# A change to a kernel

A Trainium2 kernel in Tile. Each change is traced through the code before it is run; then its result is given, and at the end why.

## The inputs

From the reference program:

~~~python
D_MODEL = 1024
BATCH = 1
SEQ = 128
DEPTH = 2
DEC_BATCH = 1
DEC_SEQ = 512
PAST_LEN = 128
GRID_W = 64
N_MIXERS = 4
GROUP_WIDTH = D_MODEL // N_MIXERS
HEAD_DIM = 64
N_HEADS = GROUP_WIDTH // HEAD_DIM
WIN_KV_HEADS = 2
WIN_GROUPS = N_HEADS // WIN_KV_HEADS
WINDOW = 128
WIN_BLOCK = 128
Q_BLOCK = 128
DIFF_DIM = HEAD_DIM // 2
REC_CHUNK = 16
FFN_HIDDEN = ((8 * D_MODEL // 3 + 255) // 256) * 256
ROPE_BASE = 10000.0
EPS = 1e-6
MASK_VALUE = -1e30
SPLIT_SIZES = ((GROUP_WIDTH,) * 4
               + (GROUP_WIDTH, WIN_KV_HEADS * HEAD_DIM, WIN_KV_HEADS * HEAD_DIM)
               + (GROUP_WIDTH,) * 3
               + (GROUP_WIDTH,) * 5)
IN_WIDTH = sum(SPLIT_SIZES)
SPLIT_POINTS = tuple(int(s) for s in np.cumsum(SPLIT_SIZES)[:-1])
kernel_name = 'hybrid_prefix_diffusion_step'
F32 = jnp.float32
~~~

The reference program's inputs, by name, type and shape:

~~~text
x_prompt: float32 [1, 128, 1024]
x_sample: float32 [1, 512, 1024]
state_ret: float32 [1, 2, 2, 4, 64, 64]
cache_win_k: float32 [1, 2, 2, 128, 64]
cache_win_v: float32 [1, 2, 2, 128, 64]
cache_diff_k: float32 [1, 2, 4, 2, 128, 32]
cache_diff_v: float32 [1, 2, 4, 128, 64]
state_hgrn: float32 [1, 2, 2, 4, 64, 64]
c: float32 [1, 1024]
c_ctx: float32 [1024]
norm1_g: float32 [2, 1024]
norm2_g: float32 [2, 1024]
w_ada: float32 [2, 1024, 6144]
b_ada: float32 [2, 6144]
w_in: float32 [2, 1024, 3584]
ret_decay: float32 [2, 2, 4]
ret_norm_g: float32 [2, 256]
win_q_norm: float32 [2, 64]
win_k_norm: float32 [2, 64]
win_sink: float32 [2, 4]
diff_q_norm: float32 [2, 32]
diff_k_norm: float32 [2, 32]
diff_lambda: float32 [2, 4, 32]
diff_norm_g: float32 [2, 256]
hgrn_lb_logits: float32 [2, 2, 256]
hgrn_norm_g: float32 [2, 256]
w_out: float32 [2, 1024, 1024]
w_ffn_in: float32 [2, 1024, 5632]
w_ffn_out: float32 [2, 2816, 1024]
~~~

## The kernel

This version passes the check below. Parts that the changes do not touch are left out, as marked.

~~~python
# ... lines 1 to 5 stand in the diff
from concourse import mybir
from concourse._compat import with_exitstack
F32 = mybir.dt.float32
F32R = mybir.dt.float32r
U8 = mybir.dt.uint8
AF = mybir.ActivationFunctionType
ALU = mybir.AluOpType
AX = mybir.AxisListType
P = 128
DM = 1024
KT = DM // P
DEPTH = 2
CTX = 128
LAT = 512
TOK = CTX + LAT
HALF = TOK // 2
HD = 64
# ... lines 23 to 27 left out
MIXERS = dict(H0="0A", H1="1B", R0="2C", R1="3D", D0="4E", D1="5F", W="6G")
# ... lines 29 to 35 left out
OUT_ORDER = (6, 7, 0, 1, 4, 5, 2, 3)
OUT_K = (HGR0, HGR0 + 1, RET0, RET0 + 1, DIF0, DIF0 + 1, WIN0, WIN0 + 1)
TABLE = {AF.Exp: "natural_log_exp_and_others", AF.Ln: "natural_log_exp_and_others",
         AF.Silu: "silu_and_others", AF.Sigmoid: "sigmoid_and_others"}
HID_TAGS = (("h_qg", 1), ("h_kk", 1), ("h_PR", 1), ("h_XY", 1), ("land", 2), ("land", 2), ("st", 4), ("st", 4))
SLOTS = dict(h_qg=1, h_PR=1, h_kk=1, h_XY=1, h_at=1, vraw=1, vtok=3, h_QK=2, O=1, land=2, st=4, kst=2, tz=2, vc=3,
             hT=0, n_sq=2, diag=3, mH=0, mR=0, g1=0, mD=0, x0=1, x1=1, x2=1, x3=1, x4=1, x5=1, x6=1, x7=1)
IN_TILES = dict(H0=(18, 20, 22, 24, 26), H1=(19, 21, 23, 25, 27), R0=(0, 2, 4, 6), R1=(1, 3, 5, 7),
                D0=(12, 14, 16), D1=(13, 15, 17), W=(10, 11, 8, 9))
def in_order(l):
    left = {letters[0]: list(IN_TILES[m]) for m, letters in MIXERS.items()}
    return [left[c].pop(0) for c in SCHEDULE[l] if c in left]
class Weave:
    def __init__(self, slots):
        self.slots = dict(slots)
# ... lines 51 to 57 left out
    def give(self, **held):
        for t, n in held.items():
            self.slots[t] += n
# ... lines 61 to 67 left out
    def run(self, schedule, jobs):
        for name in schedule:
            if name in jobs:
                need, fn = jobs[name].pop(0)
                self.take(need)
                fn()
            else:
                self.step(name)
        assert not self.chains and not any(jobs.values()), (self.chains, jobs)
@with_exitstack
def hybrid_step(ctx: ExitStack, tc: tile.TileContext, i, o):
    nc = tc.nc
    PSUM = bass.MemoryType.PSUM
    cst = ctx.enter_context(tc.tile_pool(name="cst", bufs=1))
    lay = ctx.enter_context(tc.tile_pool(name="lay", bufs=1))
    big = ctx.enter_context(tc.tile_pool(name="big", bufs=1))
    wp = ctx.enter_context(tc.tile_pool(name="wp", bufs=3))
    dr = ctx.enter_context(tc.tile_pool(name="dr", bufs=1, space=bass.MemoryType.DRAM))
    wk = ctx.enter_context(tc.tile_pool(name="wk", bufs=1))
# ... lines 87 to 96 stand in the diff
        return t
    def ps_acc():
        return psp.tile([P, 512], F32, tag="acc", name="acc", bufs=2)
    def ps_s():
        return psp.tile([P, 2, 512], F32, tag="S", name="S", bufs=2)
    def ps_t():
        return psp.tile([P, 512], F32, tag="T", name="T", bufs=1)
    def ps_o():
        return psp.tile([P, 512], F32, tag="O", name="O", bufs=1)
    def pair(tag, bufs, dt=F32):
        return wk.tile([P, 2, TOK], dt, tag=tag, name=tag, bufs=bufs)
    def landing():
        t = wk.tile([P, TOK + KEYS], F32, tag="land", name="land", bufs=2)
        return t[:, 0:TOK], t[:, TOK:]
    def one(tag, bufs, cols=TOK, dt=F32):
        return wk.tile([P, cols], dt, tag=tag, name=tag, bufs=bufs)
    def t512(cols=LAT):
        return one("t512", 3, cols)
    def spare():
        return big.tile([P, 2, TOK], F32, tag="hT", name="hT", bufs=8)
# ... lines 117 to 135 stand in the diff
    cT = cst.tile([P, KT, 32], F32, name="cT")
    G.memset(cT, 0.0)
    craw = cst.tile([P, KT, 2], F32, name="craw")
    DMA.dma_start(out=craw, in_=i["cond"])
    act(cT[:, :, 0:2], craw, AF.Silu)
# ... lines 141 to 148 left out
    ident = load_const("ident", [P, P])
# ... lines 150 to 174 left out
    def raw_tile():
        return wp.tile([P, KT, P], F32, tag="raw", name="raw", bufs=2)
    def load_w(src, nk):
        raw = raw_tile()
        w = wp.tile([P, 2, KT, P], F32R, tag="w", name="w", bufs=3)
        DMA.dma_start(out=raw[:, 0:nk], in_=src)
        S.copy(w[:, 0, 0:nk], raw[:, 0:nk])
        G.tensor_tensor(out=w[:, 1, 0:nk], in0=raw[:, 0:nk], in1=r32(w[:, 0, 0:nk]), op=ALU.subtract)
        return w
    state = {"used": 0}
    def prefetch(n):
        while len(loaded) < min(len(queue), n):
            loaded.append(load_w(*queue[len(loaded)]))
    def next_w():
# ... lines 189 to 191 left out
        w, loaded[j] = loaded[j], None
        return w, queue[j][1]
    def dense_half(w, k0, xs_, evac, hf, ps):
# ... lines 195 to 203 stand in the diff
        big_ps = ps_s() if wide else None
        for hf in range(2):
            dense_half(w, 0, xs_[:nk], evac, hf, (big_ps[:, hf] if wide else ps_acc())[:, 0:HALF])
    def dense_by_half(xs_, evac, norm, x=None):
        ws = [next_w()[0] for _ in range(2)]
        for hf in range(2):
            for n in range(KT):
                dense_half(ws[n // 4], 2 * (n % 4), xs_, evac(n), hf, ps_acc()[:, 0:HALF])
                if norm:
                    norm.add(n, hf, x)
# ... lines 214 to 219 left out
                norm.shift(hf)
    biases = [None]
    def ada(l, r, mod, room, keep):
# ... lines 223 to 230 stand in the diff
        def step(k):
            if k == 0 and not keep:
                load(0)
# ... lines 234 to 237 left out
            raw = box.pop(k)
            if k == 0 and r == 1:
                biases[0] = load_lay(l, "b_ada", [P, 6, KT])
            if k == 0:
                box["sum"] = wk.tile([P, 256], F32, tag="ada", name="ada", bufs=1)
# ... lines 243 to 248 left out
            else:
# ... lines 250 to 253 left out
                else:
                    V.tensor_tensor(out=sb, in0=sb, in1=ps[:, 0:256], op=ALU.add)
            if k == KT - 1:
                if r == 2:
                    weave.give(g1=1)
                tr = t512()[:, 0:256]
                V.transpose(out=tr, in_=sb)
                V.tensor_tensor(out=mod[:, r], in0=tr.rearrange("p (b c) -> p b c", c=32)[:, :, 0:2],
                                in1=biases[0][:, r, :, None].to_broadcast([P, KT, 2]), op=ALU.add)
        return [lambda k=k: step(k) for k in range(KT)]
    def mod_scale(mod, r, g):
        sc = lay.tile([P, KT, 2], F32, tag=f"sc{r}", name=f"sc{r}", bufs=1)
# ... lines 266 to 291 stand in the diff
        S.activation(t, y, AF.Square, scale=math.sqrt(0.5 / n))
        V.scalar_tensor_tensor(out=t, in0=ps, scalar=EPS * n, in1=t, op0=ALU.add, op1=ALU.mult)
        V.scalar_tensor_tensor(out=y, in0=t, scalar=-1.5, in1=y, op0=ALU.add, op1=ALU.mult)
    def new_h():
        return [big.tile([P, 2, TOK], F32R, tag="hT", name="hT", bufs=8) for _ in range(KT)]
    class Norm:
        CUTS = ((0, 0, CTX), (1, CTX, HALF)), ((1, HALF, TOK),)
        def __init__(self, sc, mod, r_sh, hs):
            self.sc, self.mod, self.r_sh, self.hs = sc, mod, r_sh, hs
            self.sums = [None, None]
            self.count = [0, 0]
            self.y = [None, None]
        def add(self, k, hf, x):
            sl = slice(hf * HALF, (hf + 1) * HALF)
# ... lines 306 to 310 left out
            sq = t512()[:, 0:HALF] if j > 1 else a
# ... lines 312 to 322 left out
        def scale(self, hf, x):
            if hf == 0:
                self.ts = [pair("h_QK", 2) for _ in range(2)] + [pair("h_at", 1), pair("h_XY", 1)]
            for k in range(KT):
                for c, a, b in self.CUTS[hf]:
                    V.scalar_tensor_tensor(out=self.ts[k // 2][:, k % 2, a:b], in0=x[k][:, a:b],
                                           scalar=self.sc[:, k, c:c + 1],
                                           in1=self.y[hf][:, a - hf * HALF:b - hf * HALF],
                                           op0=ALU.mult, op1=ALU.mult)
        def shift(self, hf):
            for k in range(KT):
                h, t = self.hs[k], self.ts[k // 2][:, k % 2]
                for c, a, b in self.CUTS[hf]:
                    sh = self.mod[:, self.r_sh, k, c:c + 1]
                    S.activation(h[:, 0, a:b], t[:, a:b], AF.Identity, bias=sh)
# ... lines 338 to 351 stand in the diff
        V.tensor_tensor(out=m[:, 1], in0=ob, in1=r32(m[:, 0]), op=ALU.subtract)
        return m
    def to_tok(src):
# ... lines 355 to 362 stand in the diff
        half = 16 >> (ti // 2)
        sw = t512()
        V.stream_shuffle(sw, lat, mask=[p ^ half for p in range(32)])
        V.tensor_tensor(out=lat, in0=lat, in1=rope[:, ti], op=ALU.mult)
        G.tensor_tensor(out=sw, in0=sw, in1=rope[:, ti + 1], op=ALU.mult)
        G.tensor_tensor(out=lat, in0=lat, in1=sw, op=ALU.add)
    def parts(src, tag, bufs, cols):
        t = wk.tile([P, 2, cols], F32R, tag=tag, name=tag, bufs=bufs)
        S.copy(t[:, 0], src)
        G.tensor_tensor(out=t[:, 1], in0=src, in1=r32(t[:, 0]), op=ALU.subtract)
        return t
    def q_parts(src):
        return parts(src, "st", 4, TOK)
# ... lines 376 to 384 stand in the diff
        return t
    def dup(rows, times):
        return rows.unsqueeze(0).to_broadcast([times] + list(rows.shape))
    def copy_to(dst):
        return lambda hf, sl, ps: S.copy(dst[:, sl], ps)
    def silu_gate(g):
        t = one("n_sq", 2)
        act(t, g, AF.Sigmoid)
        G.tensor_tensor(out=g, in0=g, in1=t, op=ALU.mult)
    def hgrn(l, hp, lb, gain, ms):
# ... lines 395 to 397 left out
        jobs = [lambda j=j, d=d: in_tile(copy_to(d))
                for j, d in enumerate((q, PR[:, 0], PR[:, 1], vraw, gate))]
        return jobs, lambda: hgrn_chain(l, hp, qg, PR, vraw, lb, gain, ms)
    H_LAND = dict(h_qg=1, h_PR=1, vraw=1)
    def hgrn_chain(l, hp, qg, PR, vraw, lb, gain, ms):
        q, gate = qg[:, 0], qg[:, 1]
        yield dict(vtok=1, h_kk=1, h_XY=1, h_at=1)
        vtok = to_tok(vraw)
        weave.give(vraw=1)
# ... lines 407 to 409 left out
        yield dict(n_sq=1)
        silu_gate(gate)
        weave.give(n_sq=1)
        act(XY, PR, AF.Sigmoid)
        act(kk, PR, AF.Sigmoid, scale=-1.0)
        for d in range(2):
            lbv, omv = lb[:, d, hp, 0:1], lb[:, d, hp, 1:2]
            V.tensor_scalar(out=XY[:, d], in0=XY[:, d], scalar1=omv, scalar2=lbv, op0=ALU.mult, op1=ALU.add)
            V.tensor_scalar(out=kk[:, d], in0=kk[:, d], scalar1=omv, scalar2=None, op0=ALU.mult)
        V.tensor_scalar(out=PR, in0=XY, scalar1=1e-30, scalar2=LN_LO, op0=ALU.max, op1=ALU.min)
        V.tensor_scalar(out=XY, in0=XY, scalar1=LN_LO, scalar2=None, op0=ALU.max)
        act(XY, XY, AF.Ln)
        act(PR, PR, AF.Ln, scale=1.0 / LN_LO)
        V.tensor_tensor(out=PR, in0=PR, in1=XY, op=ALU.add)
        Pf, Rb = PR[:, 0], PR[:, 1]
        Xf, Yb = XY[:, 0], XY[:, 1]
        kF, kB = kk[:, 0], kk[:, 1]
        at = pair("h_at", 1).rearrange("p a (c t) -> p a c t", t=P)
        def scores(K, Q, li):
# ... lines 429 to 439 stand in the diff
                    for a in range(2):
                        V.copy_predicated(at[:, a, c0:c1], lmask[:, li, None, :].to_broadcast([P, n, P]),
                                          ps[:, a, 0:n * P].rearrange("p (n t) -> p n t", t=P))
        yield dict(h_QK=1)
        qk = pair("h_QK", 2)
        G.tensor_tensor(out=qk[:, 1], in0=kF, in1=kB, op=ALU.add)
        scores(qk[:, 1], q, None)
        weave.give(h_QK=1)
        for li, h in enumerate(LEVELS):
            yield dict(h_QK=1)
# ... lines 450 to 452 left out
            Q, K = qk[:, 0], qk[:, 1]
# ... lines 454 to 487 left out
        yield dict(h_QK=2)
        KE = pair("h_QK", 2)
        act(KE, XY, AF.Exp)
        V.tensor_tensor(out=KE, in0=KE, in1=kk, op=ALU.mult)
        QE = pair("h_QK", 2)
# ... lines 493 to 495 left out
        st = [dict(), dict()]
        for d in range(2):
            yield dict(O=1)
            s0 = wk.tile([P, HD], F32, tag=f"h_s{d}", name=f"h_s{d}", bufs=4)
            DMA.dma_start(out=s0, in_=i["s_hgrn"][l, d, hp])
            order = (1, 2, 3, 4) if d == 0 else (4, 3, 2, 1)
            st[d][order[0]] = s0
            for n_, c in enumerate((0,) + order[:3]):
# ... lines 504 to 507 left out
                pu = ps_o()
# ... lines 509 to 511 left out
                for a in range(2):
                    r = slice(64 * a, 64 * a + 64)
                    if c == 0:
                        S.copy(sn[r], pu[r, r])
                    else:
                        V.scalar_tensor_tensor(out=sn[r], in0=st[d][c][r], scalar=decv[r, d, c:c + 1], in1=pu[r, r],
                                               op0=ALU.mult, op1=ALU.add)
                if c == 0:
                    DMA.dma_start(out=o["s_hgrn"][l, d, hp], in_=sn)
                else:
                    st[d][order[n_]] = sn
            weave.give(O=1)
# ... lines 524 to 540 stand in the diff
        S.copy(ob[:, CTX:TOK], po_l)
        yield
        yield from finish_mix(ob, gain[:, hp:hp + 1], gate)
        weave.give(h_qg=1, h_PR=1, h_kk=1, h_XY=1, h_at=1, vtok=1)
        yield dict(hT=1)
        ms[HGR0 + hp] = split_mix(ob)
        weave.give(mH=1, **{f"x{HGR0 + hp}": 1})
    def retention(l, rp, ra, gain, ms):
        (q, k), gate, vraw = landing(), x_tile(R_GATE[rp]), one("vraw", 1)
        k = k[:, 0:TOK]
        jobs = [lambda: in_tile(copy_to(q)),
                lambda: in_tile(lambda hf, sl, ps: S.mul(k[:, sl], ps, HD ** -0.5)),
# ... lines 553 to 556 left out
    def ret_chain(l, rp, q, k, gate, vraw, ra, gain, ms):
        hr = [slice(64 * a, 64 * a + 64) for a in range(2)]
        apply_rope(k[:, CTX:TOK], 0)
        apply_rope(q[:, CTX:TOK], 0)
        yield dict(n_sq=1)
        silu_gate(gate)
        weave.give(n_sq=1)
        yield dict(vtok=1)
        vtok = to_tok(vraw)
        weave.give(vraw=1)
        yield dict(st=1, kst=1)
        K, Q = k_parts(k), q_parts(q)
        yield
        ps = ps_t()
        tp(ps[:, 0:P], k[:, 0:P], ident)
        kgs = []
        for d in range(2):
            kg = wk.tile([P, P], F32, tag="ktok", name="ktok", bufs=2)
            for a in range(2):
# ... lines 576 to 583 stand in the diff
        DMA.dma_start(out=o["s_ret"][l, rp], in_=so)
        qx = {f"x{WIN0}": 1, f"x{WIN0 + 1}": 1}
        yield qx
        s0 = wk.tile([P, 2, HD], F32, tag="r_s0", name="r_s0", bufs=1)
        DMA.dma_start(out=s0, in_=i["s_ret"][l, rp])
        t = t512()
        G.iota(t, pattern=[[1, LAT]], base=1, channel_multiplier=0, allow_small_or_imprecise_dtypes=True)
        qes = []
        for d in range(2):
            qe = x_tile(WIN0 + d)[:, 0:LAT]
            act(qe, t, AF.Exp, scale=ra["sc"][:, rp, d:d + 1], bias=ra["bi"][:, rp, d:d + 1])
            V.tensor_tensor(out=qe, in0=qe, in1=q[:, CTX:TOK], op=ALU.mult)
            qes.append(qe)
        weave.give(land=1)
        tzs = []
        for a in range(2):
# ... lines 600 to 602 left out
            G.iota(tz, pattern=[[1, DELTA_W]], base=-384, channel_multiplier=-1, allow_small_or_imprecise_dtypes=True)
            for c0 in (0, DELTA_W // 2):
                te = t512()[:, 0:DELTA_W // 2]
                tc_ = tz[:, c0:c0 + DELTA_W // 2]
                V.tensor_scalar(out=te, in0=tc_, scalar1=ra["hn"][:, 0, h:h + 1], scalar2=None, op0=ALU.mult)
                V.scalar_tensor_tensor(out=tc_, in0=tc_, scalar=ra["hp"][:, 1, h:h + 1], in1=te,
                                       op0=ALU.mult, op1=ALU.min)
            act(tz, tz, AF.Exp)
            G.tensor_tensor(out=tz[:, 384:384 + P], in0=tz[:, 384:384 + P], in1=ident, op=ALU.add)
            tzs.append(tz)
# ... lines 613 to 621 stand in the diff
            c = slice(CTX + s * P, CTX + (s + 1) * P) if s < 4 else slice(0, CTX)
            qs = slice(CTX, TOK) if s < 4 else slice(0, CTX)
            w = LAT if s < 4 else CTX
            j0 = 384 - s * P if s < 4 else 384
            ps = ps_s()
            scores([ps[:, a] for a in range(2)], slice(0, w), K, c, Q, qs, hr)
            ats = []
            for a in range(2):
                at = t512()
                V.tensor_tensor(out=at[:, 0:w], in0=ps[:, a, 0:w], in1=tzs[a][:, j0:j0 + w], op=ALU.mult)
                ats.append(at)
# ... lines 633 to 640 stand in the diff
        weave.give(vtok=1, **{f"x{R_GATE[rp]}": 1})
        yield dict(hT=1)
        ms[RET0 + rp] = split_mix(ob)
        weave.give(mR=1)
    def diff(l, dp, dg, neglam, gain, ms):
        (q, k), vraw = landing(), one("vraw", 1)
        jobs = [lambda: in_tile(copy_to(q)), lambda: in_tile(copy_to(k)), lambda: in_tile(copy_to(vraw))]
        return jobs, lambda: diff_chain(l, dp, q, k, vraw, dg, neglam, gain, ms)
    D_LAND = dict(land=1, vraw=1)
    def diff_chain(l, dp, q, k, vraw, dg, neglam, gain, ms):
        DMA.dma_start(out=o["dv"][l, dp], in_=vraw[:, 0:CTX])
        DMA.dma_start(out=k[:, TOK:KEYS], in_=i["c_dk"][l, dp])
        yield dict(vc=1, vtok=1)
        vtok = to_tok(vraw)
        weave.give(vraw=1)
        vc = wk.tile([P, P], F32, tag="vc", name="vc", bufs=3)
# ... lines 657 to 663 left out
        yield dict(st=1, kst=1)
        K, Q = k_parts(k), q_parts(q)
        weave.give(land=1)
        scale = 32 ** -0.5
        held = {"st": 1, "kst": 1, f"x{DIF0 + dp}": 1}
        more = {} if dp else {"tz": 2, f"x{WIN0}": 1, f"x{WIN0 + 1}": 1}
        held.update(more)
        yield {f"x{DIF0 + dp}": 1, **more}
        ob = x_tile(DIF0 + dp)
        def soft(qt, a):
            nk = 1 if qt == 0 else 5
            if dp:
                pp = spare()
                pp = [pp[:, m] for m in range(2)]
            elif a:
                pp = [one("tz", 2, TOK) for m in range(2)]
            else:
                pp = [x_tile(WIN0 + m) for m in range(2)]
            ss = small(2, "d_ss")
            W = nk * P
            hw = P if qt == 0 else HALF
# ... lines 685 to 693 stand in the diff
                V.tensor_reduce(out=m1, in_=ps[:, 0:nh, 0:hw], axis=AX.XY, op=ALU.max)
                V.tensor_scalar(out=nb, in0=m1, scalar1=-scale, scalar2=None, op0=ALU.mult)
                act(pp[m][:, 0:W].rearrange("p (u t) -> p u t", u=nh), ps[:, 0:nh, 0:hw], AF.Exp, scale=scale, bias=nb, accum_out=ss[:, m:m + 1])
            rr = small(2, "d_rr")
            V.reciprocal(rr, ss)
            V.scalar_tensor_tensor(out=rr[:, 1:2], in0=rr[:, 1:2], scalar=neglam, in1=ss[:, 0:1], op0=ALU.mult, op1=ALU.mult)
            p0, p1 = pp[0][:, 0:W], pp[1][:, 0:W]
            V.scalar_tensor_tensor(out=p0, in0=p1, scalar=rr[:, 1:2], in1=p0, op0=ALU.mult, op1=ALU.add)
            return pp, diag(rr[:, 0:1], 0)
        def turn(qt, a, soft_):
            nk = 1 if qt == 0 else 5
            pp, dg_ = soft_
# ... lines 706 to 723 stand in the diff
            for a in range(2):
                yield dict(hT=1, diag=1) if dp else dict(diag=1)
                pps.append(soft(qt, a))
            pts = []
            for a in range(2):
                yield
                pts.append(turn(qt, a, pps[a]))
                weave.give(diag=1)
            yield dict(O=1)
            pv(qt, pts)
            weave.give(O=1)
            if dp:
                weave.give(hT=2)
        yield from finish_mix(ob, gain[:, dp:dp + 1], None)
        weave.give(vc=1, vtok=1, **held)
        yield dict(hT=1)
        ms[DIF0 + dp] = split_mix(ob)
        weave.give(mD=1)
    def window(l, wg, sink, ms):
        kv, qq = landing(), landing()
        dst = (kv[1], kv[0], qq[0], qq[1])
        jobs = [lambda d=d: in_tile(copy_to(d)) for d in dst]
        return jobs, lambda: win_chain(l, *dst, wg, sink, ms)
    W_LAND = dict(land=2)
    def win_chain(l, k, v, q0, q1, wg, sink, ms):
        DMA.dma_start(out=o["wv"][l], in_=v[:, 0:CTX])
        DMA.dma_start(out=k[:, TOK:KEYS], in_=i["c_wk"][l])
        yield dict(vc=1, vtok=1)
        vc = wk.tile([P, P], F32, tag="vc", name="vc", bufs=3)
        DMA.dma_start(out=vc, in_=i["c_wv"][l])
        vtok = to_tok(v)
# ... lines 755 to 757 left out
        yield dict(kst=1)
        K = k_parts(k)
        weave.give(land=1)
        Qs = []
        for q in (q0, q1):
# ... lines 763 to 765 left out
            Qs.append(q_parts(q[:, 0:TOK]))
        weave.give(land=1)
        held = {"st": 2, "kst": 1, f"x{WIN0}": 1, f"x{WIN0 + 1}": 1}
        yield {f"x{WIN0}": 1, f"x{WIN0 + 1}": 1}
        heads = [slice(64 * g, 64 * g + 64) for g in range(2)]
# ... lines 771 to 774 left out
                (((3 * P, 3 * P, 0),), (0, None), ("t3", "t4", "c")))
        obs = [x_tile(WIN0 + g) for g in range(2)]
        def soft(t, qt):
# ... lines 778 to 786 stand in the diff
                    V.tensor_tensor(out=blk, in0=blk, in1=wmask[:, e:e + 1].to_broadcast([P, 2, P]), op=ALU.add)
            m = small(2, "w_m")
            V.tensor_reduce(out=m, in_=ps[:, :, 0:W], axis=AX.X, op=ALU.max)
            nb, es, ss = small(2, "w_nb"), small(2, "w_es"), small(2, "w_ss")
            hh = slice(2 * t, 2 * t + 2)
            V.scalar_tensor_tensor(out=nb, in0=m, scalar=-HD ** -0.5, in1=sink[:, 1, hh], op0=ALU.mult, op1=ALU.min)
            V.tensor_tensor(out=es, in0=nb, in1=sink[:, 0, hh], op=ALU.add)
            pp = spare()
            for u in range(2):
                act(pp[:, u, 0:W], ps[:, u, 0:W], AF.Exp, scale=HD ** -0.5, bias=nb[:, u:u + 1],
                             accum_out=ss[:, u:u + 1])
            act(es, es, AF.Exp)
            V.tensor_tensor(out=ss, in0=ss, in1=es, op=ALU.add)
            V.reciprocal(ss, ss)
            for u in range(2):
                V.tensor_scalar(out=pp[:, u, 0:W], in0=pp[:, u, 0:W], scalar1=ss[:, u:u + 1], scalar2=None,
                                op0=ALU.mult)
            return pp
        def turn(qt, pp):
            n = len(plan[qt][2])
# ... lines 807 to 814 stand in the diff
            return pts
        def pv(t, qt, pts):
# ... lines 817 to 826 stand in the diff
            for qt in range(5):
                yield dict(hT=1)
                pp = soft(g, qt)
                yield
                pts = turn(qt, pp)
                yield dict(O=1)
                pv(g, qt, pts)
                weave.give(hT=1, O=1)
            ms[WIN0 + g] = obs[g]
            left[0] -= 1
            if not left[0]:
                weave.give(vc=1, vtok=1, **held)
# ... lines 839 to 851 left out
    def layer_scalars(l):
# ... lines 853 to 858 left out
        for nm, src, shp in (("dd", rdd, [P, 2, 2]), ("hp", rdh, [P, 2, NH])):
# ... lines 860 to 868 left out
        V.tensor_scalar(out=hn, in0=ra["hp"], scalar1=-1.0, scalar2=None, op0=ALU.mult)
# ... lines 870 to 878 left out
        V.tensor_scalar(out=sk[:, 1], in0=skr, scalar1=-1.0, scalar2=None, op0=ALU.mult)
# ... lines 880 to 882 left out
        V.tensor_tensor(out=dlp, in0=dlv[:, :, 0], in1=dlv[:, :, 1], op=ALU.mult)
        dls = lay.tile([P, 4], F32, tag="dls", name="dls", bufs=1)
        V.tensor_reduce(out=dls[:, 0:2], in_=dlp, axis=AX.X, op=ALU.add)
        act(dls[:, 0:2], dls[:, 0:2], AF.Exp)
        V.tensor_tensor(out=dls[:, 2:3], in0=dls[:, 1:2], in1=dls[:, 0:1], op=ALU.subtract)
        V.tensor_scalar(out=dls[:, 3:4], in0=dls[:, 2:3], scalar1=-lam_init, scalar2=None, op0=ALU.add)
        neglam = dls[:, 3:4]
        dgn = lay.tile([P, 2], F32, tag="dgn", name="dgn", bufs=1)
        V.tensor_scalar(out=dgn, in0=gains[:, 2:4], scalar1=1.0 - lam_init, scalar2=None, op0=ALU.mult)
# ... lines 892 to 895 left out
    for hf in range(2):
        for k in range(KT):
            norm.add(k, hf, x)
# ... lines 899 to 901 left out
    for f in ada(0, 1, mod, room("st", 4), True):
# ... lines 903 to 905 left out
    for hf in range(2):
        norm.scale(hf, x)
    prefetch(2)
    for f in ada(0, 0, mod, room("st", 4), True):
# ... lines 910 to 917 stand in the diff
    lmf = pair("h_QK", 2).rearrange("p u t -> p (u t)")[:, 0:len(LEVELS) * P].rearrange("p (l t) -> p l t", t=P)
    DMA.dma_start(out=lmf, in_=i["lmask"])
    G.tensor_copy(lmask, lmf)
    pcol = load_const("pcol", [P, 2])
# ... lines 922 to 924 left out
    V.tensor_tensor(out=lmx, in0=lbl[:, 0], in1=lbl[:, 1], op=ALU.max)
    V.tensor_tensor(out=lbl, in0=lbl, in1=lmx[:, None, :].to_broadcast([P, DEPTH, 4]), op=ALU.subtract)
    act(lbl, lbl, AF.Exp)
    V.tensor_tensor(out=lmx, in0=lbl[:, 0], in1=lbl[:, 1], op=ALU.add)
    V.reciprocal(lmx, lmx)
    V.tensor_tensor(out=lbl, in0=lbl, in1=lmx[:, None, :].to_broadcast([P, DEPTH, 4]), op=ALU.mult)
    lba = cst.tile([P, DEPTH, 4, 2], F32, name="lba")
    V.tensor_tensor(out=lba[:, 0, :, 0], in0=lbl[:, 0], in1=lbl[:, 0], op=ALU.subtract)
    V.tensor_tensor(out=lmx, in0=lbl[:, 0], in1=lbl[:, 1], op=ALU.add)
    V.tensor_tensor(out=lba[:, 1, :, 0], in0=lmx, in1=lbl[:, 1], op=ALU.subtract)
    V.tensor_scalar(out=lba[:, :, :, 1], in0=lba[:, :, :, 0], scalar1=-1.0, scalar2=1.0, op0=ALU.mult, op1=ALU.add)
    small_l = layer_scalars(0)
    for l in range(DEPTH):
        gains, qkg, ra, sk, neglam, dgn = small_l
# ... lines 939 to 980 left out
        def out_part(m, n0, per, k0, hf):
            if hf == 0:
                box["w"] = next_w()[0]
            nk = KT // per
# ... lines 985 to 1014 left out
        weave.take(dict(hT=1))
        weave.slots["hT"] = 0
        weave.give(x0=1, x1=1, x6=1, x7=1, h_kk=1, land=1)
# ... lines 1018 to 1048 left out
        for hf in range(2):
            sl = slice(hf * HALF, (hf + 1) * HALF)
            for k in range(KT):
                DMA.dma_start(out=(o["yT"] if l == DEPTH - 1 else xs)[k][:, sl], in_=x[k][:, sl])
        if l + 1 < DEPTH:
            mod = mod_n
def _tables():
    f = np.float32
    t = {}
# ... lines 1058 to 1065 stand in the diff
    for base, half in ((0, 16), (2, 8)):
        inv = (np.float32(10000.0) ** (-np.arange(half, dtype=f) / f(half))).astype(f)
        for p in range(P):
            ax, h, k = (p // (2 * half)) % 2, (p // half) % 2, p % half
            ang = ((row if ax == 0 else col) * inv[k]).astype(f).astype(np.float64)
            rope[p, base] = np.cos(ang)
            rope[p, base + 1] = np.sin(ang) * (-1.0 if h == 0 else 1.0)
    t["rope"] = rope
    j, c = np.arange(P)[:, None], np.arange(P)[None, :]
    big = f(-1e30)
    L = np.where(c >= j, f(0), big).astype(f)
    R = np.where(c <= j, f(0), big).astype(f)
# ... lines 1078 to 1084 left out
def _layout(a):
    L = DEPTH
# ... lines 1087 to 1093 left out
    heads = np.array([0, 2, 1, 3])
    wq = (heads[:, None] * HD + np.arange(HD)).reshape(-1)
    cols = np.arange(3584)
# ... lines 1097 to 1101 left out
    rows = np.arange(DM)
    rows[WIN0 * P:WIN0 * P + 256] = WIN0 * P + wq
    wo = a["w_out"][:, rows].reshape(L, KT, P, KT, P)[:, list(OUT_K)].transpose(0, 3, 2, 1, 4)
    for nm, k0, k1 in (("w_oa", 0, 4), ("w_ob", 4, 6), ("w_oc", 6, 8)):
        per = KT // (k1 - k0)
# ... lines 1107 to 1131 left out
def _unlayout(r):
    L = DEPTH
    y = np.ascontiguousarray(r["yT"].reshape(DM, TOK).T)
    s_ret = r["s_ret"].transpose(0, 3, 1, 2, 4).reshape(L, 2, NH, 64, 64)
    wk = r["wk"].reshape(L, 2, 64, P).transpose(0, 1, 3, 2)
# ... lines 1137 to 1140 left out
    return tuple(np.ascontiguousarray(v) for v in out)
def kernel(**inputs):
# ... lines 1143 to 1146 left out
    ins = {k: nc.dram_tensor(f"in_{k}", v.shape, mybir.dt.from_np(v.dtype), kind="ExternalInput").ap()
# ... lines 1148 to 1153 left out
~~~

## The check

Each version is built for the chip and then run in the instruction-level simulator with its race detector on. The run must end, and the outputs must be finite and agree with the reference within bounds. A version can fail by a data race, a semaphore race, a deadlock, NaN or inf, wrong values, a read of memory that it has not written, or a refusal by the build. The simulator fills memory that was never written with NaN and refuses most reads of bytes that still belong to an earlier tile. Tile gives a tile its slot at its first write; tiles of one tag take their slots in the order in which the code first writes them, while other ready work may be reordered; a deadlock over slots is found when the kernel is built.

## Change 1, to the kernel above

~~~diff
--- before.py
+++ after.py
@@ -1,5 +1,5 @@
 import math
-from contextlib import ExitStack
+from contextlib import ExitStack, contextmanager
 import numpy as np
 import concourse.bass as bass
 import concourse.tile as tile
@@ -87,10 +87,34 @@
     psp = ctx.enter_context(tc.tile_pool(name="psp", bufs=1, space=PSUM))
     V, S, G, T, DMA = nc.vector, nc.scalar, nc.gpsimd, nc.tensor, nc.sync
     weave = Weave(SLOTS)
+    run_ = {"on": False, "last": None}
+    def in_run(fn):
+        if not run_["on"]:
+            return fn()
+        if run_["last"] is None:
+            run_["last"] = fn()
+            return run_["last"]
+        with tc.high_priority():
+            e = fn()
+        no_sync(e, run_["last"])
+        run_["last"] = e
+        return e
+    @contextmanager
+    def run():
+        if run_["on"]:
+            yield
+            return
+        run_.update(on=True, last=None)
+        yield
+        run_.update(on=False, last=None)
+    def no_sync(inst, other, reason="issue order"):
+        tc.add_manual_dep(inst.ins, other.ins.name,
+                          mybir.DependencyInfo(mybir.DependencyClass.NoSync, mybir.DependencyReason.DATA),
+                          reason=reason)
     def mm(out, lhsT, rhs, start=True, stop=True):
-        T.matmul(out, lhsT=lhsT, rhs=rhs, start=start, stop=stop)
+        return in_run(lambda: T.matmul(out, lhsT=lhsT, rhs=rhs, start=start, stop=stop))
     def tp(out, in_, idn):
-        T.transpose(out, in_, idn)
+        return in_run(lambda: T.transpose(out, in_, idn))
     def load_const(name, shape, dt=F32):
         t = cst.tile(shape, dt, name=name)
         DMA.dma_start(out=t, in_=i[name])
@@ -117,19 +141,15 @@
     def small(cols, tag, bufs=4):
         return wk.tile([P, cols], F32, tag=tag, name=tag, bufs=bufs)
     table = {"kind": None, "seen": [], "open": None}
-    def after(inst, other):
-        tc.add_manual_dep(inst.ins, other.ins.name,
-                          mybir.DependencyInfo(mybir.DependencyClass.NoSync, mybir.DependencyReason.DATA),
-                          reason="activation table")
     def act(out, in_, func, **kw):
         kind = TABLE[func]
         if table["kind"] != kind:
             p = S.preload_act_table_set(kind)
             for e in table["seen"]:
-                after(p, e)
+                no_sync(p, e)
             table.update(kind=kind, seen=[], open=p)
         e = S.activation(out, in_, func, **kw)
-        after(e, table["open"])
+        no_sync(e, table["open"])
         table["seen"].append(e)
     def r32(ap):
         return ap.bitcast(F32)
@@ -195,9 +215,10 @@
         nk = len(xs_)
         sl = slice(hf * HALF, (hf + 1) * HALF)
         for k in range(nk):
-            mm(ps, w[:, 0, k0 + k], xs_[k][:, 0, sl], start=(k == 0), stop=False)
-            mm(ps, w[:, 0, k0 + k], xs_[k][:, 1, sl], start=False, stop=False)
-            mm(ps, w[:, 1, k0 + k], xs_[k][:, 0, sl], start=False, stop=(k == nk - 1))
+            with run():
+                mm(ps, w[:, 0, k0 + k], xs_[k][:, 0, sl], start=(k == 0), stop=False)
+                mm(ps, w[:, 0, k0 + k], xs_[k][:, 1, sl], start=False, stop=False)
+                mm(ps, w[:, 1, k0 + k], xs_[k][:, 0, sl], start=False, stop=(k == nk - 1))
         evac(hf, sl, ps)
     def dense(xs_, evac, wide=False):
         w, nk = next_w()
@@ -223,8 +244,9 @@
         box = {}
         def products(ps, raw, k, start, stop):
             view = raw.rearrange("p b (j q) -> p b j q", q=32)
-            for j in range(4):
-                mm(ps[32 * j:32 * j + 32, 0:256], cT[:, k, :], view[:, :, j, :], start=start, stop=stop)
+            with run():
+                for j in range(4):
+                    mm(ps[32 * j:32 * j + 32, 0:256], cT[:, k, :], view[:, :, j, :], start=start, stop=stop)
         def load(k):
             box[k] = room()
             DMA.dma_start(out=box[k], in_=i["w_ada"][l, r, k])
@@ -266,26 +288,27 @@
         V.tensor_scalar(out=sc, in0=mod[:, r], scalar1=-1.0, scalar2=-1.0, op0=ALU.mult, op1=ALU.add)
         V.tensor_tensor(out=sc, in0=sc, in1=g[:, :, None].to_broadcast([P, KT, 2]), op=ALU.mult)
         return sc
-    def block_norm(src, blk, n, apply):
-        nb = blk.shape[1]
-        w = P // nb
+    def block_norm(src, blk, spread, n, apply):
+        w = TOK // 4
         yield dict(n_sq=1)
         sq = one("n_sq", 2)
         S.activation(sq, src, AF.Square)
-        sums = ps_t()[:, 0:5 * nb]
-        for c in range(5):
-            mm(sums[:, c * nb:(c + 1) * nb], sq[:, c * P:(c + 1) * P], blk)
-        y, t = small(20, "n_y4", 2)[:, 0:5 * nb], small(20, "n_t4", 2)[:, 0:5 * nb]
+        sums = ps_t()[:, 0:w]
+        with run():
+            for c in range(4):
+                mm(sums[32 * c:32 * c + 32], blk, sq[:, c * w:(c + 1) * w])
+        y, t = sq[:, 0:w], sq[:, w:2 * w]
         rstd(sums, y, t, n)
-        V.tensor_copy(sq.rearrange("p (c b w) -> p c b w", b=nb, w=w),
-                      y.rearrange("p (c b) -> p c b", b=nb)[:, :, :, None].to_broadcast([P, 5, nb, w]))
         yield
-        ps = ps_s().rearrange("p u t -> p (u t)")[:, 0:TOK]
-        for c in range(5):
-            cs = slice(c * P, (c + 1) * P)
-            mm(ps[:, cs], sq[:, cs], ident)
+        ps = ps_s()[:, :, 0:HALF]
+        with run():
+            for c in (0, 2, 1, 3):
+                r = slice(32 * c, 32 * c + 32)
+                mm(ps[:, c // 2, c % 2 * w:(c % 2 + 1) * w], spread[r], y[r])
         apply(ps)
         weave.give(n_sq=1)
+    def in_halves(t):
+        return t.rearrange("p (u t) -> p u t", u=2)
     def rstd(ps, y, t, n):
         act(y, ps, AF.Ln, scale=1.0 / n, bias=eps)
         act(y, y, AF.Exp, scale=-0.5)
@@ -338,14 +361,14 @@
                     V.scalar_tensor_tensor(out=h[:, 1, a:b], in0=t[:, a:b], scalar=sh, in1=r32(h[:, 0, a:b]),
                                            op0=ALU.add, op1=ALU.subtract)
     def qk_norm(raw, gain, blk, n):
-        return block_norm(raw, blk, n, lambda y: V.scalar_tensor_tensor(
-            out=raw, in0=raw, scalar=gain, in1=y, op0=ALU.mult, op1=ALU.mult))
+        return block_norm(raw, *blk, n, lambda y: V.scalar_tensor_tensor(
+            out=in_halves(raw), in0=in_halves(raw), scalar=gain, in1=y, op0=ALU.mult, op1=ALU.mult))
     def finish_mix(ob, gain, gate):
         def apply(y):
-            V.scalar_tensor_tensor(out=ob, in0=ob, scalar=gain, in1=y, op0=ALU.mult, op1=ALU.mult)
+            V.scalar_tensor_tensor(out=in_halves(ob), in0=in_halves(ob), scalar=gain, in1=y, op0=ALU.mult, op1=ALU.mult)
             if gate is not None:
                 V.tensor_tensor(out=ob, in0=ob, in1=gate, op=ALU.mult)
-        return block_norm(ob, blk64, HD, apply)
+        return block_norm(ob, *blk64, HD, apply)
     def split_mix(ob):
         m = big.tile([P, 2, TOK], F32R, tag="hT", name="hT", bufs=8)
         S.copy(m[:, 0], ob)
@@ -355,8 +378,9 @@
         dst = wk.tile([P, 5, P], F32, tag="vtok", name="vtok", bufs=3)
         for c0, c1 in ((0, 4), (4, 5)):
             ps = ps_t()
-            for c in range(c0, c1):
-                tp(ps[:, (c - c0) * P:(c - c0 + 1) * P], src[:, c * P:(c + 1) * P], ident)
+            with run():
+                for c in range(c0, c1):
+                    tp(ps[:, (c - c0) * P:(c - c0 + 1) * P], src[:, c * P:(c + 1) * P], ident)
             S.copy(dst[:, c0:c1], ps[:, 0:(c1 - c0) * P].rearrange("p (c f) -> p c f", f=P))
         return dst
     def apply_rope(lat, ti):
@@ -376,9 +400,10 @@
     def k_parts(src):
         return parts(src, "kst", 2, src.shape[1])
     def scores(ps, cols, K, kc, Q, qc, rows):
-        for n, (kp, qp) in enumerate(((0, 0), (0, 1), (1, 0))):
-            for r, p in zip(rows, ps):
-                mm(p[:, cols], K[r, kp, kc], Q[r, qp, qc], start=(n == 0), stop=(n == 2))
+        with run():
+            for n, (kp, qp) in enumerate(((0, 0), (0, 1), (1, 0))):
+                for r, p in reversed(list(zip(rows, ps))):
+                    mm(p[:, cols], K[r, kp, kc], Q[r, qp, qc], start=(n == 0), stop=(n == 2))
     def diag(col, n):
         t = wk.tile([P, P], F32, tag="diag", name="diag", bufs=3)
         (V, V)[n % 2].tensor_scalar(out=t, in0=ident, scalar1=col, scalar2=None, op0=ALU.mult)
@@ -429,11 +454,12 @@
             for c0, c1 in ((0, 4), (4, 5)):
                 ps = ps_s()
                 n = c1 - c0
-                for c in range(c0, c1):
-                    for a in range(2):
-                        r = slice(64 * a, 64 * a + 64)
-                        cs = slice(c * P, (c + 1) * P)
-                        mm(ps[:, a, (c - c0) * P:(c - c0 + 1) * P], K[r, cs], Q[r, cs])
+                with run():
+                    for c in range(c0, c1):
+                        for a in range(2):
+                            r = slice(64 * a, 64 * a + 64)
+                            cs = slice(c * P, (c + 1) * P)
+                            mm(ps[:, a, (c - c0) * P:(c - c0 + 1) * P], K[r, cs], Q[r, cs])
                 if li is None:
                     S.copy(at[:, :, c0:c1].rearrange("p a c t -> p a (c t)"), ps[:, :, 0:n * P])
                 else:
@@ -524,17 +550,18 @@
         yield {f"x{HGR0 + hp}": 1}
         po = ps_s()
         po_c, po_l = po[:, 0], po[:, 1]
-        for c in range(5):
-            for a in range(2):
-                r = slice(64 * a, 64 * a + 64)
-                dst = po_c[r, 0:P] if c == 0 else po_l[r, (c - 1) * P:c * P]
-                mm(dst, vtok[:, c, r], at[:, a, c], start=True, stop=(c == 0))
-            if c > 0:
-                for d in range(2):
-                    for a in range(2):
-                        r = slice(64 * a, 64 * a + 64)
-                        mm(po_l[r, (c - 1) * P:c * P], st[d][c][r], QE[r, d, c * P:(c + 1) * P],
-                           start=False, stop=(d == 1))
+        with run():
+            for c in range(5):
+                for a in range(2):
+                    r = slice(64 * a, 64 * a + 64)
+                    dst = po_c[r, 0:P] if c == 0 else po_l[r, (c - 1) * P:c * P]
+                    mm(dst, vtok[:, c, r], at[:, a, c], start=True, stop=(c == 0))
+                if c > 0:
+                    for d in range(2):
+                        for a in range(2):
+                            r = slice(64 * a, 64 * a + 64)
+                            mm(po_l[r, (c - 1) * P:c * P], st[d][c][r], QE[r, d, c * P:(c + 1) * P],
+                               start=False, stop=(d == 1))
         weave.give(h_QK=2)
         ob = x_tile(HGR0 + hp)
         S.copy(ob[:, 0:CTX], po_c[:, 0:P])
@@ -576,8 +603,9 @@
                 S.mul(kg[:, hr[a]], ps[:, hr[a]], ra["g"][:, d, 2 * rp + a:2 * rp + a + 1])
             kgs.append(kg)
         pu = ps_t()
-        for d in range(2):
-            mm(pu[:, d * P:(d + 1) * P], kgs[d], vtok[:, 0])
+        with run():
+            for d in (1, 0):
+                mm(pu[:, d * P:(d + 1) * P], kgs[d], vtok[:, 0])
         so = wk.tile([P, 2, HD], F32, tag="r_so", name="r_so", bufs=1)
         for a in range(2):
             S.copy(so[hr[a]], pu[hr[a], 0:2 * P].rearrange("p (d v) -> p d v", d=2)[:, :, hr[a]])
@@ -613,9 +641,10 @@
         yield dict(O=1)
         ob = x_tile(RET0 + rp)
         po = ps_o()
-        for d in range(2):
-            for a in range(2):
-                mm(po[hr[a]], s0[hr[a], d], qes[d][hr[a]], start=(d == 0), stop=False)
+        with run():
+            for d in range(2):
+                for a in range(2):
+                    mm(po[hr[a]], s0[hr[a], d], qes[d][hr[a]], start=(d == 0), stop=False)
         weave.give(**qx)
         for s in range(5):
             yield
@@ -633,8 +662,9 @@
             if s == 4:
                 S.copy(ob[:, CTX:TOK], po)
                 po = ps_o()
-            for a in range(2):
-                mm(po[hr[a], 0:w], vtok[:, (1 + s) % 5, hr[a]], ats[a][:, 0:w], start=(s == 4), stop=(s >= 3))
+            with run():
+                for a in (1, 0):
+                    mm(po[hr[a], 0:w], vtok[:, (1 + s) % 5, hr[a]], ats[a][:, 0:w], start=(s == 4), stop=(s >= 3))
         S.copy(ob[:, 0:CTX], po[:, 0:P])
         weave.give(O=1, st=1, kst=1, tz=2)
         yield from finish_mix(ob, gain[:, rp:rp + 1], gate)
@@ -685,9 +715,11 @@
             nh = 1 if qt == 0 else 2
             pss = [ps_s() for _ in range(2)]
             rows = [slice(32 * (2 * a + m), 32 * (2 * a + m) + 32) for m in range(2)]
-            for hf in range(nh):
-                c0 = 0 if qt == 0 else CTX + hf * HALF
-                scores([ps[:, hf] for ps in pss], slice(0, hw), Q, slice(qt * P, (qt + 1) * P), K, slice(c0, c0 + hw), rows)
+            with run():
+                for hf in range(nh):
+                    c0 = 0 if qt == 0 else CTX + hf * HALF
+                    scores([ps[:, hf] for ps in pss], slice(0, hw), Q, slice(qt * P, (qt + 1) * P),
+                           K, slice(c0, c0 + hw), rows)
             for m in range(2):
                 ps = pss[m]
                 m1, nb = small(1, "d_m1"), small(1, "d_nb")
@@ -706,18 +738,20 @@
             p0, pt = pp
             for k0, k1 in (((0, 1),) if qt == 0 else ((0, 4), (4, 5))):
                 ps = ps_t()
-                for k in range(k0, k1):
-                    mm(ps[:, (k - k0) * P:(k - k0 + 1) * P], p0[:, k * P:(k + 1) * P], dg_)
+                with run():
+                    for k in range(k0, k1):
+                        mm(ps[:, (k - k0) * P:(k - k0 + 1) * P], p0[:, k * P:(k + 1) * P], dg_)
                 S.copy(pt[:, k0 * P:k1 * P], ps[:, 0:(k1 - k0) * P])
             return pt
         def pv(qt, pts):
             nk = 1 if qt == 0 else 5
             po = ps_o()
-            for k in range(nk):
-                for a in range(2):
-                    r = slice(64 * a, 64 * a + 64)
-                    v = vtok[:, 0, r] if qt == 0 else vtok[:, 1 + k, r] if k < 4 else vc[:, r]
-                    mm(po[r, 0:P], v, pts[a][:, k * P:(k + 1) * P], start=(k == 0), stop=(k == nk - 1))
+            with run():
+                for k in reversed(range(nk)):
+                    for a in (1, 0):
+                        r = slice(64 * a, 64 * a + 64)
+                        v = vtok[:, 0, r] if qt == 0 else vtok[:, 1 + k, r] if k < 4 else vc[:, r]
+                        mm(po[r, 0:P], v, pts[a][:, k * P:(k + 1) * P], start=(k == nk - 1), stop=(k == 0))
             S.copy(ob[:, qt * P:(qt + 1) * P], po[:, 0:P])
         for qt in range(5):
             pps = []
@@ -778,9 +812,10 @@
             keys, mk, vals = plan[qt]
             W = len(vals) * P
             ps = ps_s()
-            for k0, n, d0 in keys:
-                scores([ps[:, g] for g in range(2)], slice(d0, d0 + n), Qs[t], slice(qt * P, (qt + 1) * P),
-                       K, slice(k0, k0 + n), heads)
+            with run():
+                for k0, n, d0 in keys:
+                    scores([ps[:, g] for g in range(2)], slice(d0, d0 + n), Qs[t], slice(qt * P, (qt + 1) * P),
+                           K, slice(k0, k0 + n), heads)
             for e in range(2):
                 if mk[e] is not None:
                     blk = ps[:, :, mk[e] * P:(mk[e] + 1) * P]
@@ -807,8 +842,9 @@
             pts = []
             for u in range(2):
                 ps = ps_t()
-                for k in range(n):
-                    tp(ps[:, k * P:(k + 1) * P], pp[:, u, k * P:(k + 1) * P], ident)
+                with run():
+                    for k in range(n):
+                        tp(ps[:, k * P:(k + 1) * P], pp[:, u, k * P:(k + 1) * P], ident)
                 pt = pp[:, u, 0:n * P]
                 S.copy(pt, ps[:, 0:n * P])
                 pts.append(pt)
@@ -817,10 +853,11 @@
             vals = plan[qt][2]
             po = ps_o()
             n = len(vals)
-            for k in range(n):
-                for g in range(2):
-                    v = vc[:, heads[g]] if vals[k] == "c" else vtok[:, int(vals[k][1]), heads[g]]
-                    mm(po[heads[g], 0:P], v, pts[g][:, k * P:(k + 1) * P], start=(k == 0), stop=(k == n - 1))
+            with run():
+                for k in range(n):
+                    for g in (1, 0):
+                        v = vc[:, heads[g]] if vals[k] == "c" else vtok[:, int(vals[k][1]), heads[g]]
+                        mm(po[heads[g], 0:P], v, pts[g][:, k * P:(k + 1) * P], start=(k == 0), stop=(k == n - 1))
             S.copy(obs[t][:, qt * P:(qt + 1) * P], po[:, 0:P])
         left = [2]
         def group(g):
@@ -910,8 +947,8 @@
         f()
     for hf in range(2):
         norm.shift(hf)
-    blk64 = load_const("blk64", [P, 2])
-    blk32 = load_const("blk32", [P, 4])
+    blk64 = load_const("blk64", [P, 32]), load_const("spr64", [P, P])
+    blk32 = load_const("blk32", [P, 32]), load_const("spr32", [P, P])
     rope = load_const("rope", [P, 4, LAT])
     wmask = load_const("wmask", [P, 2, P])
     lmask = cst.tile([P, len(LEVELS), P], U8, name="lmask")
@@ -1058,8 +1095,9 @@
     t["ident"] = np.eye(P, dtype=f)
     t["ones"] = np.ones((P, P), f)
     p_ = np.arange(P)
-    t["blk64"] = (p_[:, None] // 64 == np.arange(2)).astype(f)
-    t["blk32"] = (p_[:, None] // 32 == np.arange(4)).astype(f)
+    for w in (64, 32):
+        t[f"blk{w}"] = (p_[:, None] // w == np.arange(32)).astype(f)
+        t[f"spr{w}"] = (p_[:, None] % 32 == p_ // w).astype(f)
     tok = np.arange(LAT)
     row, col = (tok // 64).astype(f), (tok % 64).astype(f)
     rope = np.zeros((P, 4, LAT), f)
~~~

### Trace

1. The hunks, in order.
 - Import: `contextmanager`.
 - `run_`, `in_run`, `run`, `no_sync`; `mm` and `tp` now go through `in_run` (every PE instruction that uses these helpers).
 - `after` becomes `no_sync` in `act`.
 - `dense_half` and `products`: runs of three and four matmuls.
 - `block_norm`: operand roles swapped, new `spread`, `y` and `t` moved into `sq` (tag `n_sq`); tags `n_y4` and `n_t4` dropped; tags `T` and `S` used as before.
 - `qk_norm` and `finish_mix`: views through `in_halves`.
 - `to_tok`, `scores`, hgrn scores and output, retention (three places), diff `soft`/`turn`/`pv`, window `soft`/`turn`/`pv`: runs, some with reversed order.
 - Constants `blk64`, `blk32`, `spr64`, `spr32`, in the kernel and in `_tables`.

2. The run helper. On the first trip of `dense_half`, `run_["last"] is None`, so the first matmul is issued plainly and stored. The second goes through `with tc.high_priority()` and then `no_sync(e, run_["last"])`; the third is linked to the second. Argument order: the passing `after(p, e)` made the table load `p` follow earlier `e`, and `no_sync(e, table["open"])` makes `e` follow the load. The first argument is therefore the later instruction, and `no_sync(e, last)` points forward in code order. On leaving, `last` becomes None, so separate runs are not linked. Both helpers return the instruction, so `.ins` exists on the stored value.

3. Nesting. Diff `soft` opens `run()` and calls `scores`, which opens it again. The inner generator sees `run_["on"]` true, yields once and returns, without clearing the state; the chain continues through both halves. Does any weave `yield` sit inside a run, so that another chain's matmuls join it? In `block_norm` the bare `yield` stands between two runs. In `ret_chain`, `yield` follows `for s in range(5):` outside the run. In hgrn, `yield {f"x{HGR0 + hp}": 1}` precedes its run. No printed run contains one.

4. Can the new edges close a cycle over slots? All new edges run from earlier to later in code. The hardest case is diff `soft`: `pss = [ps_s() for _ in range(2)]` with `bufs=2`, and the reversed loop first writes `pss[1]`, then `pss[0]`. Slots follow first writes, so `pss[1]` takes the first and `pss[0]` the second. Each waits only for earlier S tiles, whose readers precede this run in code. Nothing in the run needs a read of `pss[1]` before `pss[0]` is written. With `hf=1`, the same tiles' second banks are written and no slot is asked for. Priority changes preference, not tag order. No cycle appears.

5. Accumulation flags under reversed order. In `scores`, `start=(n == 0)` and `stop=(n == 2)` still bracket each bank's three products; the rows reverse inside each `n`. In diff `pv` with nk=5, k runs 4,3,2,1,0, with start at k=4 and stop at k=0; with nk=1, k=0 has both. The two values of `a` write partitions 0-63 and 64-127 of the bank, which are different quadrants, so the start of one does not clear the other's bits. Retention and window `pv` swap only `a` or `g`. Retention `pu` runs d=1, then d=0, with start and stop each, in disjoint columns with no accumulation. The sums are unchanged apart from rounding order.

6. `block_norm`, first half. `w` = 640/4 = 160. For c=0: output `sums[0:32]`, lhsT `blk` [128,32], rhs `sq[:, 0:160]`, giving [32,160]. For c=3: output partitions 96-127, rhs columns 480-639. Output starts 0, 32, 64, 96 are legal column tiles. 160 fp32 is 640 bytes of one bank, and all 128 partitions are written. For blk64, row 0 of each quadrant holds the sum over channels 0-63, row 1 over 64-127, and rows 2-31 are zero.

7. Do the zero rows give a NaN? `act(y, ps, AF.Ln, scale=1.0 / n, bias=eps)` takes ln(1e-6), provided `eps` holds EPS; its definition is not printed. Exp with scale -0.5 gives about 1000. Then t = 0.5/n · 1e6, times EPS·n, is about 0.5, and (0.5 - 1.5)·1000 = -1000. This is finite, and zero weights multiply it later. The negative sign was already in the passing `rstd`, which is unchanged.

8. `y, t = sq[:, 0:w], sq[:, w:2 * w]` overwrites columns 0-319 of the tile the sums read. The Ln reads all four quadrants of `sums`, hence follows all four matmuls, which have then finished reading `sq`; Tile also tracks the write after read. `n_sq` is given back only after `apply(ps)`, past the last read of `y`. In `rstd` the second operand `t` is SBUF and only `ps` is PSUM, so the one-PSUM-input limit is met.

9. `block_norm`, second half. `ps_s()[:, :, 0:HALF]` is [128,2,320]. The order gives:
 - c=0: rows 0-31, bank 0, columns 0-159.
 - c=2: rows 64-95, bank 1, columns 0-159.
 - c=1: rows 32-63, bank 0, columns 160-319.
 - c=3: rows 96-127, bank 1, columns 160-319.

 `spr64[p,q] = (p % 32 == q // 64)`, so output row q takes `y[32c + q//64]`, token c·160+t. Token 480 lies at half 1, column 160, which is c=3. For blk32, q//32 picks rows 0-3. Every read column is written, and both operands start at the same partition.

10. Do c=0 and c=1 collide? They are different row tiles, 0 and 32, writing all four quadrants of one bank, with no semaphore between them. The Trainium skill (PSUM) states that two row tiles may not access one bank at once, and that software must synchronise them. Its TensorE page gives start and completion in program order, which does not exclude overlap. The intervening c=2 separates them by one instruction, but c=2 uses another row group and can itself run beside c=0. On silicon this is a real exposure. The bytes are disjoint and neither accumulates, so a model that executes PE writes in order gets correct values. Whether the race detector counts PE against PE within a bank is not printed. This stays open as a possible B.

11. Other row-tile pairs. Hgrn scores send a=0 and a=1 to different banks. Window `scores` sends g to `ps[:, g]`; diff sends m to separate tiles. Hgrn `po_l[r]` and retention `po[hr[a]]` pair different row tiles with different quadrants of a bank, which the Trainium skill (PSUM) measures as clean for other engine pairs; its same-tiling error is stated for one bank × quadrant. These close.

12. The views. `in_halves` makes [128,2,320] from 640 columns, matching `ps` and the token split in step 9. Output and first input are the same view elementwise, and `y` is the only PSUM tensor. The gate multiply keeps flat [128,640].

13. Constants. `blk64` is [128,32] by broadcasting, `spr64` [128,128]; the load shapes match. `load_const` reads `i[name]`, and the names agree. The lines that copy `_tables` entries to the inputs are left out; their declaration takes `v.shape`. Callers in left-out lines pass `blk64` or `blk32` on to `qk_norm`, which unpacks `*blk`. Growth is about 1.2 KiB per partition, less the two removed small tags; the total cannot be formed.

14. Weighing. Arithmetic, flags, slots and lifetimes close. The riskiest new access is `mm(ps[:, c // 2, ...], spread[r], y[r])`, where row tiles 0 and 32 share a bank. For values it closes on disjoint columns with each product a complete group; for the hardware's bank rule it does not close. The forecast is a pass, with a PSUM bank conflict as the main alternative.

Verdict before the run: it passes the check (chance of passing: 66 in 100).

### Result

The version failed with a data race.

~~~text
PsumBankConflict: PSUM bank conflict (core 0): PE WRITE(S_2017) and the earlier PE WRITE(S_2017) both use PSUM bank 4, partitions 0-31, and nothing orders them: the earlier instruction is PE instruction #1032 and engine PE is only synchronized with PE instructions through #1007. PSUM collision: two Tensor Engine matmuls from different row tiles (stationary operands at SBUF partitions 0 and 32, tiling mode 32x128) write the same PSUM bank quadrant (partitions 0-127 and 0-127) without ordering. The PE array runs different row tiles of one tiling mode concurrently; on trn2 this is NRT error 1004 (PSUM_COLLISION) at 4 or more fp32 columns per matmul and silently wrong sums at 1-2 columns.
Prior Instruction I-2018 :  PE Matmult wait:S[DVE_49]>=243 out=[dt.float32@S_2017_set:[[1024, 128], [1, 160]]] in=[dt.float32@n_sq_1954_set:[[640, 32], [1, 160]], dt.float32@spr64_383_set:[[128, 32], [1, 128]]] start_tensor_calc=True stop_tensor_calc=True tile_size=(32, 128) tile_position=(0, 0) 
Current Instruction I-2020 :  PE Matmult out=[dt.float32@S_2017_set+160:[[1024, 128], [1, 160]]] in=[dt.float32@n_sq_1954_set+20480:[[640, 32], [1, 160]], dt.float32@spr64_383_set+4096:[[128, 32], [1, 128]]] start_tensor_calc=True stop_tensor_calc=True tile_size=(32, 128) tile_position=(32, 0) 
~~~

## Trying a fix

Step 10 found it: instructions I-2018 and I-2020 are its c=0 and c=1, row tiles 0 and 32 in bank 4 of S_2017; c=2 and c=3 pair likewise. A repair must give each row tile its own bank; two S tiles in turn do so without more SBUF.

~~~diff
--- before.py
+++ after.py
@@ -301,10 +301,11 @@
         rstd(sums, y, t, n)
         yield
-        ps = ps_s()[:, :, 0:HALF]
-        with run():
-            for c in (0, 2, 1, 3):
-                r = slice(32 * c, 32 * c + 32)
-                mm(ps[:, c // 2, c % 2 * w:(c % 2 + 1) * w], spread[r], y[r])
-        apply(ps)
+        for u in range(2):
+            ps = ps_s()[:, :, 0:w]
+            with run():
+                for v in range(2):
+                    r = slice(32 * (2 * u + v), 32 * (2 * u + v) + 32)
+                    mm(ps[:, v], spread[r], y[r])
+            apply(slice(u * HALF, (u + 1) * HALF), ps)
         weave.give(n_sq=1)
     def in_halves(t):
@@ -362,11 +363,12 @@
                                            op0=ALU.add, op1=ALU.subtract)
     def qk_norm(raw, gain, blk, n):
-        return block_norm(raw, *blk, n, lambda y: V.scalar_tensor_tensor(
-            out=in_halves(raw), in0=in_halves(raw), scalar=gain, in1=y, op0=ALU.mult, op1=ALU.mult))
+        return block_norm(raw, *blk, n, lambda sl, y: V.scalar_tensor_tensor(
+            out=in_halves(raw[:, sl]), in0=in_halves(raw[:, sl]), scalar=gain, in1=y, op0=ALU.mult, op1=ALU.mult))
     def finish_mix(ob, gain, gate):
-        def apply(y):
-            V.scalar_tensor_tensor(out=in_halves(ob), in0=in_halves(ob), scalar=gain, in1=y, op0=ALU.mult, op1=ALU.mult)
+        def apply(sl, y):
+            V.scalar_tensor_tensor(out=in_halves(ob[:, sl]), in0=in_halves(ob[:, sl]), scalar=gain, in1=y,
+                                   op0=ALU.mult, op1=ALU.mult)
             if gate is not None:
-                V.tensor_tensor(out=ob, in0=ob, in1=gate, op=ALU.mult)
+                V.tensor_tensor(out=ob[:, sl], in0=ob[:, sl], in1=gate[:, sl], op=ALU.mult)
         return block_norm(ob, *blk64, HD, apply)
     def split_mix(ob):
~~~

Row tiles 0 and 32 write the two banks of one S tile, 64 and 96 those of the next, 160 columns each. Half u covers tokens 320u to 320u+319, so the values stand. Each S tile is read before the code asks for another, so two slots suffice. Left-out callers likely reach block_norm only through the two patched functions. The main risk is a fault later in the run that the first one hid. Chance of passing: 84 in 100.

The patched version passed the check.

The run confirms that the bank conflict is gone and that the values agree; the patched version was not run on a chip. The patch cures the fault, giving up the single four-matmul run and single `apply`. "A repair must give each row tile its own bank" is too strong: a real wait would serve. The callers are a guess at left-out lines.

## Why change 1 failed

The deciding rule is that of the Trainium skill (PSUM): two TensorE writes from different row tiles of one tiling mode into one bank × quadrant at the same time raise an error, and software must keep them apart. Queue order and a `no_sync` edge add no wait.

Before the change, `mm(ps[:, cs], sq[:, cs], ident)` had 128-row operands, which occupy a single row tile.

A chip would be harmed too: the message gives NRT error 1004 for such writes at four or more fp32 columns, and these write 160.

The trace in hindsight. Step 10 had the pair and the rule, but left the matter open with "Whether the race detector counts PE against PE within a bank is not printed".

The check runs with the race detector on, and the page that step 10 cites gives a measured error for two TensorE writes from different row tiles into one bank × quadrant. It also says that a different address there still collides. With no wait between the two, that was enough to expect a data race.

Step 14 let the pass rest on "disjoint columns with each product a complete group". That bears on the bytes and the accumulation bits, while the collision goes by bank × quadrant.

Step 11 rightly closed the pairs it lists, which differ in bank or in quadrant.

To carry over. When matmuls are split by operand start partition into several row tiles, list bank and written quadrants per tile; two tiles of one tiling mode that share both need real ordering, or separate banks or quadrants. Disjoint columns, an interposed matmul or an issue-order edge does not supply it.
